# A change to a kernel

A Trainium2 kernel in Tile. Each change is traced through the code before it is run; then its result is given, and at the end why.

## The inputs

From the reference program:

~~~python
D_MODEL = 1024
BATCH = 1
SEQ = 4096
DEPTH = 1
DEC_BATCH = 8
DEC_SEQ = 8
PAST_LEN = 4096
PAGE_SIZE = 128
HEAD_DIM = 64
ATTN_HEADS = D_MODEL // 128
KV_HEADS = max(1, ATTN_HEADS // 4)
Q_PER_KV = ATTN_HEADS // KV_HEADS
ATTN_DIM = ATTN_HEADS * HEAD_DIM
KV_DIM = KV_HEADS * HEAD_DIM
WINDOW = 128
ATTN_BLOCK = WINDOW
MEM_HEADS = 4
MEM_DIM = MEM_HEADS * HEAD_DIM
N_MEM = 256
CONV_DIM = D_MODEL - ATTN_DIM - MEM_DIM
CONV_W = 3
CONV_BUF = CONV_W - 1
MIX_DIM = CONV_DIM + ATTN_DIM + MEM_DIM
IN_DIM = 4 * CONV_DIM + 2 * ATTN_DIM + 2 * KV_DIM + 2 * MEM_DIM
RMS_EPS = 1e-6
kernel_name = "hymba_conv_swa_sink_memxattn_step"
_drawn_inputs = setup_inputs
def setup_inputs(seed: int = 0) -> dict:
    key = jax.random.key(seed)
    ks = jax.random.split(key, 20)
    f32 = jnp.float32
    nrm = lambda k, shp, sc: jax.random.normal(k, shp, f32) * sc
    return {
        "x_prompt": nrm(ks[0], (BATCH, SEQ, D_MODEL), 1.0),
        "x_sample": nrm(ks[1], (DEC_BATCH, DEC_SEQ, D_MODEL), 1.0),
        "mem_prompt": nrm(ks[2], (BATCH, N_MEM, D_MODEL), 1.0),
        "cache_win_k": nrm(ks[3], (DEPTH, DEC_BATCH, WINDOW, KV_HEADS, HEAD_DIM), 1.0),
        "cache_win_v": nrm(ks[4], (DEPTH, DEC_BATCH, WINDOW, KV_HEADS, HEAD_DIM), 1.0),
        "state_conv": nrm(ks[5], (DEPTH, DEC_BATCH, CONV_BUF, CONV_DIM), 1.0),
        "cache_mem_k": nrm(ks[6], (DEPTH, DEC_BATCH, N_MEM, MEM_HEADS, HEAD_DIM), 1.0),
        "cache_mem_v": nrm(ks[7], (DEPTH, DEC_BATCH, N_MEM, MEM_HEADS, HEAD_DIM), 1.0),
        "norm_pre": 1.0 + nrm(ks[8], (DEPTH, D_MODEL), 0.05),
        "norm_post": 1.0 + nrm(ks[9], (DEPTH, D_MODEL), 0.05),
        "norm_mem": 1.0 + nrm(ks[10], (DEPTH, D_MODEL), 0.05),
        "w_in": nrm(ks[11], (DEPTH, D_MODEL, IN_DIM), D_MODEL ** -0.5),
        "conv_w": nrm(ks[12], (DEPTH, CONV_W, CONV_DIM), CONV_W ** -0.5),
        "attn_sinks": nrm(ks[13], (DEPTH, ATTN_HEADS), 0.5),
        "w_mem_kv": nrm(ks[14], (DEPTH, D_MODEL, 2 * MEM_DIM), D_MODEL ** -0.5),
        "w_out": nrm(ks[15], (DEPTH, MIX_DIM, D_MODEL), MIX_DIM ** -0.5),
    }
def setup_inputs(seed=0):
    import zlib
    import numpy as np
    out = dict(_drawn_inputs(seed))
    spreads = {}
    factors = {'attn_sinks': 8.0}
    for name, (base, spread) in spreads.items():
        noise = np.random.default_rng([zlib.crc32(name.encode()), seed]).standard_normal(out[name].shape)
        drawn = base * np.exp(spread * noise) if base else spread * noise
        out[name] = jnp.asarray(drawn.astype(out[name].dtype))
    for name, factor in factors.items():
        out[name] = (out[name] * factor).astype(out[name].dtype)
    return out
~~~

## The kernel

This version passes the check below. Parts that the changes do not touch are left out, as marked.

~~~python
from contextlib import ExitStack
import concourse.bass as bass
import concourse.tile as tile
from concourse import mybir
from concourse.masks import make_identity
from concourse._compat import with_exitstack
F32 = mybir.dt.float32
F32R = mybir.dt.float32r
U8 = mybir.dt.uint8
AF = mybir.ActivationFunctionType
ALU = mybir.AluOpType
AX = mybir.AxisListType
P = 128
D = 1024
KT = D // P
KH = KT // 2
HD = 64
NS = 64
NB = 8
NT = 4096 + NS
HW = 260
NBLK = NT // (2 * HW)
CT = 256
NCH = 4096 // CT
EPS = 1e-6
SCALE = 0.125
NEG = -3.0e38
PRODUCTS = (("A11", "B11"), ("A12", "B21"), ("S2", "T2"), ("S3", "T3"), ("S1", "T1"), ("S4", "B22"), ("A22", "T4"))
NP_ = len(PRODUCTS)
PHASES = (((8, 9), (14, 15), (16, 17), (12, 13)), ((0, 1), (2, 3), (4, 5), (6, 7)), ((10, 11), (18, 19), (20, 21)))
PLAIN_BLOCKS = 2
def f(ap):
    return ap.bitcast(F32)
@with_exitstack
def hybrid_layer(ctx: ExitStack, tc: tile.TileContext, a: dict):
    nc = tc.nc
    TE, V, S, G, DMA = nc.tensor, nc.vector, nc.scalar, nc.gpsimd, nc.sync
    const = ctx.enter_context(tc.tile_pool(name="const", bufs=1))
    tiny = ctx.enter_context(tc.tile_pool(name="tiny", bufs=3))
    gpre = const.tile([P, KT], F32, name="gpre")
    S.dma_start(gpre, a["gpre"])
    ident = const.tile([P, P], F32, name="ident")
    make_identity(nc, ident)
    ones = const.tile([P, P], F32, name="ones")
    G.memset(ones, 1.0)
    mhalf = const.tile([P, 8], F32, name="mhalf")
    G.memset(mhalf, -0.5)
    gmem = const.tile([P, KT], F32, name="gmem")
    convw = const.tile([P, 2, 3], F32, name="convw")
    zs = const.tile([P, 14, NS], F32, name="zs")
    diag = const.tile([P, 2 * HW], F32, name="mix_s")
    mix_s = diag[:, : 8 * NS].rearrange("p (k n) -> p k n", n=NS)
    rowd = [tc.dram_tile([2 * HW], F32, name=f"rowd{b}") for b in range(NBLK)]
    hd = [{o: tc.dram_tile([P, KH, HW], F32, name=f"hd{b}_{o}") for o in ("B12", *(o for _, o in PRODUCTS))}
          for b in range(NBLK)]
# ... lines 56 to 59 left out
    wa = ctx.enter_context(tc.tile_pool(name="wa", bufs=3 * NP_))
    pa = ExitStack()
    wb_stack = ExitStack()
    wb = wb_stack.enter_context(tc.tile_pool(name="wb", bufs=NP_, side="right"))
    psa = ExitStack()
    place = ctx.enter_context(tc.tile_pool(name="place", bufs=1)).tile([P, 2, KH, HW], F32, name="place")
    hxp = pa.enter_context(tc.tile_pool(name="hx", bufs=4))
    hp = pa.enter_context(tc.tile_pool(name="hp", bufs=2))
# ... lines 68 to 70 left out
    def z_pool(where, name, w=2):
        return where.enter_context(tc.tile_pool(name=name, bufs=1))
    def open_phase(ph):
        nonlocal tp, natp, pa2, pa1
        if ph == 0:
            z = [z_pool(kept_z, f"z{n}") for n in range(4)]
            natp = own.enter_context(tc.tile_pool(name="nat", bufs=2))
# ... lines 78 to 82 left out
        else:
            tp = own.enter_context(tc.tile_pool(name="t2", bufs=6))
            z = [z_pool(own, n) for n in ("z8", "z9", "y0", "y1", "z10", "y2")]
            zp[2], zp[1] = [z[0], z[1], z[4]], [z[2], z[3], z[5]]
        if ph < 2:
            tp = own.enter_context(tc.tile_pool(name=f"t{ph}", bufs=(7, 9)[ph]))
        if ph != 1:
            psa.close()
            pa2 = psa.enter_context(tc.tile_pool(name=f"pa{ph}", bufs=2, space=bass.MemoryType.PSUM))
            if ph == 2:
                pa1 = psa.enter_context(tc.tile_pool(name="pa1", bufs=1, space=bass.MemoryType.PSUM))
    tp = natp = pa2 = pa1 = None
    def accumulator(i, w, name):
        if w == 2:
            return pa2.tile([P, 2, 512], F32, tag="xy"[i % 2], name=name, bufs=2 if pa1 is None else 1)
        return pa1.tile([P, 1, 512], F32, tag="xy"[i % 2], name=name)
    def z_tile(w, name):
        pool = zp[w].pop(0)
        used[w].append(pool)
        return pool.tile([P, w, 2, HW], F32, tag="z", name=name)
    def z_done(order):
        for w in zp:
            zp[w] += [used[w][i] for i in order if i < len(used[w])]
            used[w] = []
    late = []
    def flush():
        for fn in late:
            fn()
        late.clear()
    store_queue = [G]
    def store(dst, src):
        if store_queue[0] is G:
            G.dma_start(dst, src)
        else:
            late.append(lambda: DMA.dma_start(dst, src))
    def temp(name):
        return tp.tile([P, 2 * HW if 1 in zp else 2 + 2 * HW], F32, tag="t", name=name)
    def w_slot(qi, name):
        return (wa if qi < 3 else wb).tile([P, 2, 512], F32R, tag="w", name=name)
    def w_raw(pair, o):
        return a["w_in"][pair[int(o[1]) - 1]][:, 512 * (int(o[2]) - 1) : 512 * int(o[2])]
    def w_split(w, raw):
        copy = S.copy(w[:, 0], raw)
        if store_queue[0] is DMA:
            tc.keep_in_program_order(copy)
        V.tensor_tensor(w[:, 1], raw, f(w[:, 0]), op=ALU.subtract)
    def w_load(ph, qi, o, queue=DMA):
        pair = PHASES[ph][qi]
        raw = temp(f"wr{ph}_{qi}{o}")[:, :512]
        queue.dma_start(raw, w_raw(pair, o) if o[0] == "A" else sd[pair][o])
        return raw
# ... lines 134 to 151 left out
    def to_dram(pair):
        sd[pair] = {}
        def keep(o, t):
            sd[pair][o] = tc.dram_tile([P, 512], F32, name=f"sd{pair[0]}{o}")
            store(sd[pair][o], t)
        return keep
    def x_tile(ph, b, o):
        kept = () if ph + b == 0 else ("B11", "B21") if (ph, b) == (0, 1) else ("B12", "B22")
        return place[:, kept.index(o)] if o in kept else hxp.tile([P, KH, HW], F32, tag="hx", name=f"x{ph}_{b}{o}")
    def x_load(ph, b, o, parts=KH):
        kh, g0 = int(o[1]) - 1, (2 * b + int(o[2]) - 1) * HW
        t = x_tile(ph, b, o)
        g = g0
        while g < g0 + HW:
            src, off, n = (a["xt0"], g, 320) if g < 320 else (a["xt"][(g - 320) // 384], (g - 320) % 384, 384)
            w = min(n - off, g0 + HW - g)
            for k in range(0, KH, parts):
                DMA.dma_start(t[:, k : k + parts, g - g0 : g - g0 + w], src[:, KH * kh + k : KH * kh + k + parts, off : off + w])
            g += w
        return t
    RG = 104
    rows = {}
    nat, sq, after_nat = {}, [0], [14]
    row_loads, row_spreads = [], {}
    def rows_load(b, again=False):
        rows[b] = (temp(f"rb{b}")[:, : 2 * HW] if again else natp.tile([P, 2 * HW], F32, tag="rb", name=f"rb{b}"))
        DMA.dma_start(rows[b], rowd[b].partition_broadcast(P))
    def row_load(j):
        if j < 5 * NBLK:
            g = RG * j - NS
            if 2 <= j < 10 or 12 <= j < 14:
                t = (wa if j < 7 or j == 12 else wb).tile([P, 2, 512], F32, tag="w", name=f"nat{j}")
                t = nat[j] = t.rearrange("p a n -> p (a n)")
            else:
                t = nat[j] = natp.tile([P, D], F32, tag="nat", name=f"nat{j}")
# ... lines 187 to 191 left out
    def row_step():
# ... lines 193 to 196 left out
        if i == 0:
            nat["r"] = tiny.tile([P, 8], F32, tag="r", name=f"r{b}", bufs=3)
# ... lines 199 to 204 left out
        if i == 4:
# ... lines 206 to 212 left out
            if b > 0:
                row_spreads[b] = 4
    def rows_diag():
        for i in range(5):
            V.tensor_scalar(diag[:RG, RG * i : RG * (i + 1)], ident[:RG, :RG], nat["factors"][:RG, i : i + 1], None, op0=ALU.mult)
    def rows_product(b):
        acc = pa2.tile([P, 2, 512], F32, tag="y", name=f"rows_y{b}", bufs=2)[:, :, :HW]
        for half in range(2):
            TE.matmul(acc[:, half], ones[:RG], diag[:RG, HW * half : HW * half + HW], start=True, stop=True)
        rows[b] = natp.tile([P, 2 * HW], F32, tag="rb", name=f"rb{b}")
        S.copy(rows[b].rearrange("p (a n) -> p a n", a=2), acc)
    def row_queue():
        for j in row_loads:
            row_load(j)
        row_loads.clear()
        for b in [b for b, n in row_spreads.items() if n == 1]:
            rows_load(b)
        for b in list(row_spreads):
            row_spreads[b] -= 1
            if row_spreads[b] == 0:
                del row_spreads[b]
    def gain_of(o, k):
        kk = KH * (int(o[1]) - 1) + k
        return gpre[:, kk : kk + 1]
    def gain(x, o):
        for k in range(KH):
            S.mul(x[:, k], x[:, k], gain_of(o, k))
    def scale(x, b, o):
        rb = rows[b][:, HW * (int(o[2]) - 1) : HW * int(o[2])]
        V.tensor_tensor(x, x, rb.unsqueeze(1).to_broadcast([P, KH, HW]), op=ALU.mult)
        if b >= PLAIN_BLOCKS or o != "B12":
            store(hd[b][o], x)
    def t_sum(ph, b, o):
        ops = xs[ph, b]
        if o in ("T1", "T2"):
            ops[o] = hxp.tile([P, KH, HW], F32, tag="hx", name=f"x{ph}_{b}{o}")
            x, y = ("B12", "B11") if o == "T1" else ("B22", "T1")
        else:
            x, y = ("B22", "B12") if o == "T3" else ("B21", "T2")
            ops[o] = ops["B12"] if o == "T3" else ops["B21"]
        ins = V.tensor_tensor(ops[o], ops[x], ops[y], op=ALU.subtract)
        if ph == 1:
            if store_queue[0] is DMA:
                tc.keep_in_program_order(ins)
            store(hd[b][o], ops[o])
    def split(src, name):
        hi = hp.tile([P, KH, HW], F32R, tag="hi", name=f"hi{name}")
        lo = hp.tile([P, KH, HW], F32R, tag="lo", name=f"lo{name}")
        S.copy(hi, src)
        V.tensor_tensor(lo, src, f(hi), op=ALU.subtract)
        return hi, lo
    def product(w, h, bank, first=True, last=True):
        i = 0
        for k in range(KH):
            ks = slice(k * P, (k + 1) * P)
            for l, r in ((w[:, 0, ks], h[0][:, k]), (w[:, 0, ks], h[1][:, k]), (w[:, 1, ks], h[0][:, k])):
                TE.matmul(bank[:, :HW], l, r, start=first and i == 0, stop=last and i == 3 * KH - 1)
                i += 1
# ... lines 271 to 289 left out
    def flat(z):
        return z.rearrange("p a n -> p (a n)")
    def tokens(b):
        return slice(2 * HW * b, 2 * HW * (b + 1))
# ... lines 294 to 307 left out
    def finish_v(b, z):
        t = temp(f"v{b}")[:, : 2 * HW]
        S.copy(t, flat(z))
        if b == 0:
            S.copy(zs[:, 5, :], t[:, :NS])
        if b == NBLK - 1:
            store(a["o_vp"], t[:, 2 * HW - P :])
        store(vd[:, tokens(b)], t)
    def finish_gate(b, z, idx, zsi):
        z = flat(z)
        th = temp(f"th{b}_{idx}")[:, : 2 * HW]
        S.activation(th, z, AF.Tanh, scale=0.5)
        V.scalar_tensor_tensor(th, th, 1.0, z, op0=ALU.add, op1=ALU.mult)
        if b == 0:
            V.tensor_copy(zs[:, zsi, :], th[:, :NS])
        store(md[idx, :, tokens(b)], th)
    ub_prev, us_of = [None, None], []
    def us_load():
        for ct in range(2):
            us_of.append(tiny.tile([P, NB, 10], F32, tag="us", name=f"us{ct}", bufs=2))
            DMA.dma_start(us_of[ct][:, :, 0:2], a["convst"][ct])
    def finish_conv_gate(b, ct, zg):
        zg = flat(zg)
        th = temp(f"cth{b}_{ct}")[:, : 2 * HW]
        S.activation(th, zg, AF.Tanh, scale=0.5)
        V.scalar_tensor_tensor(zg, th, 1.0, zg, op0=ALU.add, op1=ALU.mult)
    def finish_conv(b, ct, zc, zh, zg, zb):
# ... lines 335 to 349 left out
        ub_prev[ct] = tiny.tile([P, 2], F32, tag=f"tail{ct}", name=f"tail{b}_{ct}", bufs=2)
# ... lines 351 to 353 left out
        acc = temp(f"cacc{b}_{ct}")[:, :n]
# ... lines 355 to 370 left out
        jobs = []
# ... lines 372 to 394 left out
    def h_load(i):
        if i < len(steps) and steps[i][0] == 2:
            ph, b, p = steps[i]
            o = PRODUCTS[p][1]
            t = hxp.tile([P, KH, HW], F32, tag="hx", name=f"x{ph}_{b}{o}")
            DMA.dma_start(t, hd[b][o])
            xs.setdefault((ph, b), {})[o] = t
    def h_split(i):
        if i < len(steps):
            ph, b, p = steps[i]
            o = PRODUCTS[p][1]
            hs[i] = split(xs[ph, b][o], f"{ph}_{b}{o}")
    def x_of(ph, b, o, parts=KH):
        if ph == 0 or b < PLAIN_BLOCKS:
            t = x_load(ph, b, o, parts)
        else:
            t = x_tile(ph, b, o)
            DMA.dma_start(t, hd[b][o])
        xs.setdefault((ph, b), {})[o] = t
    def x_gain(ph, b, o):
        if ph == 0 or b < PLAIN_BLOCKS:
            gain(xs[ph, b][o], o)
    def x_scale(ph, b, o):
        if ph == 0 or b < PLAIN_BLOCKS:
            scale(xs[ph, b][o], b, o)
    def x_ready(ph, b, o):
        x_gain(ph, b, o)
        x_scale(ph, b, o)
    def next_block(ph, b, p):
        nph, nb = (ph, b + 1) if b + 1 < NBLK else (ph + 1, 0)
        load = lambda o: lambda: x_of(nph, nb, o)
        ready = lambda o: lambda: x_ready(nph, nb, o)
        jobs = []
        if nph < 2:
            jobs += {0: "B11", 3: "B21 B12", 4: "B22"} .get(p, "").split() if ph == 0 else \
                    {0: "B11", 3: "B21", 4: "B12", 5: "B22"}.get(p, "").split()
            jobs = [load(o) for o in jobs]
        if ph == 0:
            jobs.insert(0, row_queue)
            if 1 <= p < 6:
                jobs.append(row_step)
        if p == 1 and nph == 1 and nb < PLAIN_BLOCKS:
            jobs.append(lambda: rows_load(nb, nb > 0))
        if nph < 2:
            jobs += [ready(o) for o in {4: "B11", 5: "B21 B12", 6: "B22"}.get(p, "").split()]
            if p == 6:
                jobs.append(lambda: t_sum(nph, nb, "T1"))
        return jobs
    PLAIN = (("A21", "B11", "x"), ("A11", "B11", "y"), ("A22", "B21", "x"), ("A12", "B21", "y"),
             ("A21", "B12", "x"), ("A11", "B12", "y"), ("A22", "B22", "x"), ("A12", "B22", "y"))
    raw0, zz, pending, h0, kept = {}, {}, {}, {}, {}
    def x_split(b, o, meanwhile=lambda: None):
        x = xs[0, b][o]
        h0[b, o] = hi, lo = [hp.tile([P, KH, HW], F32R, tag=n, name=f"{n}0_{b}{o}") for n in ("hi", "lo")]
        for k in range(KH):
            if k == 1:
                meanwhile()
            g = gain_of(o, k)
            S.mul(hi[:, k], x[:, k], g)
            V.scalar_tensor_tensor(lo[:, k], x[:, k], g, f(hi[:, k]), op0=ALU.mult, op1=ALU.subtract)
    def first_w(o, *qs):
        for q in qs or range(4):
            raw0[q, o] = w_load(0, q, o, S if o == "A21" else DMA)
    def first_fill(o, q, raw=None):
        ws[0, q, o] = w_slot(q, f"w0_{q}{o}")
        w_split(ws[0, q, o], raw0.pop((q, o)) if raw is None else raw)
    def first_sums(q, k):
        def again(o):
            t, w = temp(f"wa{q}{o}")[:, :512], ws[0, q, o]
            V.tensor_tensor(t, f(w[:, 0]), f(w[:, 1]), op=ALU.add)
            return t
# ... lines 466 to 475 left out
            V.tensor_tensor(t12, t12, again("S2") if q == 3 else kept[q, "S2"], op=ALU.subtract)
    def first_fills(q, *os):
        for o in os:
            first_fill(o, q, kept[q, o])
    def z_rows(b, row):
        def one(z):
            z = z.rearrange("p a b n -> p a (b n)")
            V.tensor_tensor(z, z, rows[b].unsqueeze(1).to_broadcast([P, 2, 2 * HW]), op=ALU.mult)
        return [lambda z=zz[b][q][row]: one(z) for q in range(2)]
    def plain_jobs(b, s):
        gains = lambda b, *os: [lambda o=o: x_gain(0, b, o) for o in os]
        scales = lambda b, *os: [lambda o=o: x_scale(0, b, o) for o in os]
        parts = lambda b, o: [lambda: x_split(b, o)]
        fill = lambda o: [lambda q=q: first_fill(o, q) for q in range(4)]
        sums = lambda q, k: [lambda: first_sums(q, k)]
        fills = lambda q, *os: [lambda o=o: first_fills(q, o) for o in os]
        done = lambda b, row: finish(0, b, zz[b], row)
        row = [row_step]
        return {
            (0, 0): lambda: [*fill("A11"), *parts(0, "B21")],
            (0, 1): lambda: fill("A22"),
            (0, 2): lambda: [*fill("A12"), *parts(0, "B12"), *row],
            (0, 3): lambda: [*sums(0, 0), *row, *sums(0, 1), *fills(0, "S2"), *row],
            (0, 4): lambda: [*parts(0, "B22"), *fills(0, "S3", "S1"), *row, *fills(0, "S4"), *row],
            (0, 5): lambda: [*sums(1, 0), *row, *sums(1, 1), *fills(1, "S2", "S3"), *row],
            (0, 6): lambda: [*parts(1, "B11"), *row, *fills(1, "S1", "S4"), *sums(3, 0), *row],
            (0, 7): lambda: [*row, *fills(3, "S2", "S3"), lambda: rows_diag()],
            (1, 0): lambda: [*parts(1, "B21"), *row, *row, lambda: rows_product(0), *z_rows(0, 1)],
            (1, 1): lambda: [*z_rows(0, 0), *done(0, 1), *row, *row],
            (1, 2): lambda: [*parts(1, "B12"), *done(0, 0), *fills(3, "S1"), *row],
            (1, 3): lambda: [*sums(2, 0), *row],
            (1, 4): lambda: [*parts(1, "B22"), lambda: rows_diag(), *gains(2, "B11"), lambda: rows_product(2), *sums(2, 1),
                             *fills(2, "S2"), *row],
            (1, 5): lambda: [*fills(2, "S3", "S1", "S4"), *gains(2, "B21"), *scales(2, "B11"), *row],
            (1, 6): lambda: [*gains(2, "B12"), *scales(2, "B21", "B12"), *row],
            (1, 7): lambda: [lambda: h_split(0), *gains(2, "B22"), *scales(2, "B22"), lambda: t_sum(0, 2, "T1"), *row,
                             *z_rows(1, 1)],
        }[b, s]()
    def plain_loads(b, s):
# ... lines 515 to 519 left out
        if (b, s) == (0, 1):
            first_w("A12")
        for nb, o in {(0, 1): [(0, "B12")], (0, 2): [(0, "B22")], (0, 3): [(1, "B11")], (0, 4): [(1, "B21")],
                      (0, 6): [(1, "B12")], (0, 7): [(1, "B22")], (1, 2): [(2, "B11")], (1, 3): [(2, "B21")],
                      (1, 4): [(2, "B12")], (1, 5): [(2, "B22")]}.get((b, s), ()):
            x_of(0, nb, o)
        row_queue()
# ... lines 527 to 547 left out
    in_order.enter_context(tc.manual_schedule(engines={mybir.EngineType.PE, mybir.EngineType.DVE, mybir.EngineType.SP,
                                                       mybir.EngineType.Activation, mybir.EngineType.Pool}))
    x_of(0, 0, "B11", 2)
    first_w("A21")
    S.mul(tiny.tile([P, 8], F32, tag="mx", name="table"), mhalf, 1.0)
# ... lines 553 to 555 left out
    for _ in range(9):
# ... lines 557 to 567 left out
    pending[0] = [*ends[:2], *z_rows(1, 0), *ends[2:]]
    ends = finish(0, 1, zz[1], 0)
    pending[1], pending[2] = ends[:3], ends[3:]
    pending[3] = [lambda: first_sums(3, 1), lambda: first_fills(3, "S4")]
    right = ctx.enter_context(ExitStack())
    mem_stack = ExitStack()
    mss = const.tile([P, 4], F32, name="mss")
    third = {}
    def third_start():
        keep = right.enter_context(tc.tile_pool(name="memkv", bufs=1, side="right"))
        third["mk"] = keep.tile([P, 2, 4, 256], F32R, name="mk")
        third["mkv"] = keep.tile([P, 2, 512], F32, name="mkv")
        third["vt"] = keep.tile([P, P], F32, name="vt")
        sink, nsink = (keep.tile([P, 8], F32, name=n) for n in ("sink", "nsink"))
        third["sink"], third["nsink"] = sink, nsink
        wmask = third["wmask"] = keep.tile([P, 2, P], U8, name="wmask")
        negs = third["negs"] = keep.tile([P, 2, P], F32, name="negs")
# ... lines 585 to 589 left out
        third["pre"] = right.enter_context(tc.tile_pool(name="pre", bufs=1, side="right"))
        third["mem"] = mem_stack.enter_context(tc.tile_pool(name="mem", bufs=3, side="right"))
        third["ps"] = psa.enter_context(tc.tile_pool(name="psm", bufs=2, space=bass.MemoryType.PSUM))
        tc.keep_in_program_order(DMA.dma_start(gmem, a["gmem"]))
    def mem_load(k):
        xm = third["mem"].tile([P, 256], F32, tag="xm", name=f"xm{k}")
        DMA.dma_start(xm, a["memt"][:, k, :])
        wm = third["mem"].tile([P, 512], F32, tag="wm", name=f"wm{k}")
        DMA.dma_start(wm, a["wmem"][:, k, :])
        third[k] = xm, wm
    def mem_rows(i):
        m, c = divmod(i, 2)
        third["rows", i] = t = temp(f"mnat{i}")[:, :512]
        DMA.dma_start(t, a["mem_n"][m * P : (m + 1) * P, 512 * c : 512 * c + 512])
    def mem_row_sums(i):
        t = third.pop(("rows", i))
        tc.keep_in_program_order(S.activation(t, t, AF.Square, accum_out=mss[:, i : i + 1]))
    def mem_rms():
        V.tensor_tensor(mss[:, 0:4:2], mss[:, 0:4:2], mss[:, 1:4:2], op=ALU.add)
        V.tensor_scalar(mss[:, 0:4:2], mss[:, 0:4:2], 1.0 / D, EPS, op0=ALU.mult, op1=ALU.add)
        G.tensor_tensor(mss[:, 0:4:2], mss[:, 0:4:2], mhalf[:, 0:2], op=ALU.pow)
    def mem_product(k):
        if k == 0:
            third["acc"] = [third["ps"].tile([P, 512], F32, tag="m", name=f"mem_acc{m}") for m in range(2)]
        xm, wm = third.pop(k)
        xs = temp(f"xs{k}")[:, :512].bitcast(F32R).rearrange("p (a n) -> p a n", a=2)
        wh = third["mem"].tile([P, 512], F32R, tag="wh", name=f"wh{k}", bufs=1)
# ... lines 617 to 626 left out
    def mem_out():
        for m in range(2):
            o = third["mkv"][:, m, :]
            V.tensor_scalar(o, third["acc"][m], mss[:, 2 * m : 2 * m + 1], None, op0=ALU.mult)
            store(a["o_memk"][m * P : (m + 1) * P, :], o[:, 0:256])
            store(a["o_memv"][m * P : (m + 1) * P, :], o[:, 256:512])
    def mem_keys():
        mk, mkv = third["mk"], third["mkv"]
        t = third["ps"].tile([P, 512], F32, tag="m", name="mkt").rearrange("p (j m k) -> p j m k", j=2, m=2)
# ... lines 636 to 647 left out
        jobs = []
# ... lines 649 to 669 left out
    def first_chunk():
        mem_stack.close()
        third["work"] = mem_stack.enter_context(tc.tile_pool(name="work", bufs=5, side="right"))
        chunk_load(0)
        chunk = chunks[0]
        chunk.load_mix()
        third["chunk"] = pieces = [lambda: chunk.values(None)]
        for left, right_, both in chunk.pairs():
            pieces += [lambda u=u, n=n: [next(u, None) for _ in range(n)] for n in (2, 1) for u in (left, right_)] + [both]
# ... lines 679 to 681 left out
    raws = {}
    def next_load(nph, q, o, dst=None):
        if dst is None:
            raws[q, o] = w_load(nph, q, o)
        else:
            raws[q, o] = dst
            DMA.dma_start(dst, w_raw(PHASES[nph][q], o) if o[0] == "A" else sd[PHASES[nph][q]][o])
    def next_fill(nph, q, o):
        ws[nph, q, o] = w_slot(q, f"w{nph}_{q}{o}")
        w_split(ws[nph, q, o], raws.pop((q, o)))
    def next_loads(o, rows_place=False):
        jobs = []
        for h in range(2):
            def pair(h=h):
                t = natp.tile([P, D], F32, tag="nat", name=f"wn{h}{o}") if rows_place else None
                for j in range(2):
                    next_load(1, 2 * h + j, o, t[:, 512 * j : 512 * j + 512] if rows_place else None)
            jobs.append(pair)
        return jobs
    def next_fills(o):
        return [lambda q=q: next_fill(1, q, o) for q in range(4)]
    wo, wo_raw = [[None, None] for _ in range(KT)], {}
    def wo_load(j):
        h, k = divmod(j, KT)
        wo_raw[j] = temp(f"wor{j}")[:, :512]
        DMA.dma_start(wo_raw[j], a["w_out"][k][:, 512 * h : 512 * h + 512])
    def wo_split(j):
        h, k = divmod(j, KT)
        wo[k][h] = wa.tile([P, 2, 512], F32R, tag="w", name=f"wo{k}_{h}")
        w_split(wo[k][h], wo_raw.pop(j))
    last = NBLK - 1
    SWITCH = {(0, last - 1, 6): lambda: next_loads("A11", True),
              (0, last, 1): lambda: [*next_fills("A11"), *next_loads("A12"), *next_loads("S2", True)],
              (0, last, 3): lambda: [*next_fills("A12"), *next_fills("S2"), *next_loads("S3")],
              (0, last, 5): lambda: next_fills("S3"),
              (1, 0, 0): lambda: next_loads("S1"),
              (1, 0, 1): lambda: next_loads("S4"),
              (1, 0, 3): lambda: [*next_fills("S1"), *next_loads("A22")],
              (1, 0, 4): lambda: next_fills("S4"),
              (1, 0, 5): lambda: next_fills("A22")}
    def input_projection():
        for i, (ph, b, p) in enumerate(steps):
# ... lines 724 to 742 left out
            jobs = list(pending.pop(i, ()))
            if ph < 2 and p < 3:
                jobs.insert(0, lambda: t_sum(ph, b, f"T{p + 2}"))
            if ph < 2:
                jobs += next_block(ph, b, p)
            if (ph, b, p) == (0, last, 2):
                jobs.append(us_load)
            if ph == 2:
                jobs += third_jobs(b, p)
            if (ph, b) in sums_at and p in (2, 3, 4):
                jobs.append(lambda pair=sums_at[ph, b], k=p - 2: w_sums(pair, k, sums_to[pair]))
            if i > 0 and steps[i - 1][0] == 1 and steps[i - 1][1] == NBLK - 1:
                o = PRODUCTS[steps[i - 1][2]][0]
                for q in range(len(PHASES[2])):
                    jobs.append(lambda q=q, o=o: next_load(2, q, o))
                    pending.setdefault(i + 1, []).append(lambda q=q, o=o: next_fill(2, q, o))
            if ph == 2 and b == last and p > 0:
                for j in ((0, 1, 2), (3, 4, 5), (6, 7, 8), (9, 10), (11, 12, 13), (14, 15))[p - 1]:
                    jobs.append(lambda j=j: wo_load(j))
                    pending.setdefault(i + 1, []).append(lambda j=j: wo_split(j))
# ... lines 763 to 769 left out
            for q in quads:
                w = min(2, len(quads) - q // 2 * 2)
                if q % 2 == 0:
                    if p < 2:
                        zz[b][q // 2][1 - p] = z_tile(w, f"z{ph}_{b}_{q}_{1 - p}")
                    acc = accumulator(i, w, f"c{ph}_{b}_{q}_{p}")
                product(ws[ph, q, PRODUCTS[p][0]], hs[i], acc[:, q % 2])
                if q % 2 == w - 1:
                    evict(p, acc, *zz[b][q // 2])
# ... lines 779 to 784 left out
            if p >= 5:
                ends = finish(ph, b, zz[b], p - 5)
                now = 2 if ph == 0 and b < NBLK - 1 else 1 if ph == 1 and b == 0 else len(ends)
                pending.setdefault(i + 1, []).extend(ends[:now])
                pending.setdefault(i + 2, []).extend(ends[now:])
        for i in sorted(pending):
            for fn in pending[i]:
                fn()
        flush()
    chunks = {}
    def open_attention():
        nonlocal ps, mixp, wp, xp, vp, bp, bq, yp
        own.close()
        mem_stack.close()
        psa.close()
        pa.close()
        ps = {tag: ctx.enter_context(tc.tile_pool(name=f"ps{tag}", bufs=1 if tag == "pv" else 2, space=bass.MemoryType.PSUM))
              for tag in ("z", "t", "pv", "s")}
        vp = ctx.enter_context(tc.tile_pool(name="vp", bufs=5, side="right"))
        yp = ctx.enter_context(tc.tile_pool(name="yp", bufs=2, side="right"))
        bq = att.enter_context(tc.tile_pool(name="bq", bufs=1))
        wp = att.enter_context(tc.tile_pool(name="wp", bufs=2))
        xp = att.enter_context(tc.tile_pool(name="xp", bufs=2))
        bp = att.enter_context(tc.tile_pool(name="bp", bufs=1))
        mixp = att.enter_context(tc.tile_pool(name="mixp", bufs=1))
        late = att.enter_context(tc.tile_pool(name="late", bufs=1))
        third["neg"] = late.tile([P, 4, 192], F32, name="sneg")
        third["scol"] = late.tile([P, 2], F32, name="scol")
        DMA.dma_start(third["neg"], a["smask"])
        DMA.dma_start(third["scol"][:, 0:1], a["sinkcol"])
    ps = mixp = wp = xp = vp = bp = bq = yp = None
    att = ctx.enter_context(ExitStack())
    def psum(tag, name):
        if ps is None:
            return third["ps"].tile([P, 512], F32, tag="m", name=name)
        if tag == "pv":
            return ps[tag].tile([P, 2, 512], F32, tag=tag, name=name)[:, 0]
        return ps[tag].tile([P, 512], F32, tag=tag, name=name)
    def work(pool, shape, tag, name, **kw):
        if ps is None:
            return third["work"].tile(shape, F32, tag="u", name=name)
        return pool.tile(shape, F32, tag=tag, name=name, **kw)
    class Pipe:
        def __init__(self):
            self.waiting, self.due, self.t = [], {}, 0
        def add(self, pair):
            left, right, both = pair
            self.waiting += [(left, None), (right, both)]
        def start(self):
            values, transposes, factors = self.due.pop(self.t, ([], [], []))
            at = lambda n: self.due.setdefault(self.t + n, ([], [], []))
            if self.waiting:
                unit, both = self.waiting.pop(0)
                next(unit)
                at(1)[2].append(unit)
# ... lines 840 to 847 left out
        def drain(self):
            while self.waiting or self.due:
                self.start()
    def both_values(o, left, right):
        n = len(left)
        for i in range(n):
            for half, steps in enumerate((left, right)):
                v, p = steps[i]
                cs = slice(64 * half, 64 * half + 64)
                TE.matmul(o[cs], v[:, cs], p, start=i == 0, stop=i == n - 1, tile_position=(0, 64 * half))
    class Chunk:
        def __init__(self, c):
            self.c = c
            self.t0 = NS + CT * c
            self.ts = slice(self.t0, self.t0 + CT)
        def pool(self, q=False):
            return third["pre"] if self.c == 0 or self.c % 2 else bq if q else bp
        def load_keys(self):
            c, t0 = self.c, self.t0
            self.kst = self.pool().tile([P, 4, P + CT], F32R, tag="k", name=f"kst{c}")
            lo = P if c == 0 else 0
            if c == 0:
                G.memset(f(self.kst[:, :, 0:P]), 0.0)
            for kvh in range(2):
                for half in range(2):
                    G.dma_start(self.kst[half * 64 : half * 64 + 64, 2 * kvh : 2 * kvh + 2, lo:],
                                  qd[:, 0, kvh * 64 : kvh * 64 + 64, t0 - P + lo : t0 + CT].rearrange("a p n -> p a n"))
            self.vT = self.pool().tile([P, CT], F32, tag="vT", name=f"vT{c}")
            DMA.dma_start(self.vT, vd[:, self.ts])
        def load_queries(self):
            self.q = self.pool(True).tile([P, 12, CT], F32R, tag="q", name=f"q{self.c}")
            for part in range(2):
                for hh in range(2):
                    half = hh if part == 0 else 1 - hh
                    G.dma_start(self.q[half * 64 : half * 64 + 64, hh::2, :],
                                  qd[part, 1:7, hh * 64 : hh * 64 + 64, self.ts].rearrange("j p n -> p j n"))
        def load_mix(self):
            if self.c % 3 == 0:
                self.mix = place.rearrange("p a k n -> p (a k n)")[:, : KT * CT].rearrange("p (k n) -> p k n", k=KT)
            else:
                self.mix = (yp if self.c % 3 == 2 else mixp).tile([P, KT, CT], F32, tag="mix", name=f"mix{self.c}", bufs=1)
            DMA.dma_start(self.mix, md[:, :, self.ts].rearrange("k p n -> p k n"))
        def values(self, vt_prev):
            self.vts = [vt_prev]
            for i in range(2):
                t = psum("t", f"vtp{self.c}_{i}")
                TE.transpose(t[:, 0:P], self.vT[:, i * P : i * P + P], ident)
                if self.c == 0:
                    vt = third["vt"] if i else third["work"].tile([P, P], F32, tag="v", name="vt0_0", bufs=1)
                else:
                    vt = vp.tile([P, P], F32, tag="v", name=f"vt{self.c}_{i}")
                S.mul(vt, t[:, 0:P], 0.5)
                self.vts.append(vt)
        def pairs(self):
            w, x = [self.window_pair(i) for i in range(2)], [self.cross_pair(i) for i in range(2)]
            return [w[0], x[0], w[1], x[1]]
        def cross_pair(self, j):
            pts = [[], []]
            def both():
                o = psum("pv", f"xo{self.c}_{j}")[:, :CT]
                both_values(o, *([(third["mkv"][:, kt, 256 + j * P : 256 + (j + 1) * P], pts[hh][kt]) for kt in range(2)]
                                 for hh in range(2)))
                gate = self.mix[:, 2 + j, :]
                V.tensor_tensor(gate, gate, o, op=ALU.mult)
            return *(self.cross_unit(2 * j + hh, pts[hh]) for hh in range(2)), both
        def cross_unit(self, h, pts):
            c, nb = self.c, CT // P
            q = self.q[:, h]
            p = work(xp, [P, nb, 256], "p", f"xp{c}_{h}")
            mx, nm, den, rd = (tiny.tile([P, 4], F32, tag=n, name=f"x{n}{c}_{h}") for n in ("mx", "nm", "den", "rd"))
            s = psum("s", f"xs{c}_{h}").rearrange("p (b k) -> p b k", b=nb)
            for i in range(nb):
                for part in range(2):
# ... lines 921 to 929 left out
            yield 1
            pt = work(xp, [P, 2, CT], "xpt", f"xpt{c}_{h}")
            for kt in range(2):
                t = psum("t", f"xt{c}_{h}_{kt}")
                for i in range(nb):
                    TE.transpose(t[:, i * P : (i + 1) * P], p[:, i, kt * P : (kt + 1) * P], ident)
                (S.copy if kt else V.tensor_copy)(pt[:, kt], t[:, :CT])
                pts.append(pt[:, kt])
        def window_pair(self, i):
            steps = [[], []]
            def both_halves():
                o = ps["pv"].tile([P, 2, 512], F32, tag="pv", name=f"wo{self.c}_{i}")[:, :, :256]
                o = o.rearrange("p a (h q) -> p a h q", h=4)
                for n in range(2):
                    for kvh in range(2):
                        cs = slice(64 * kvh, 64 * kvh + 64)
                        v, p3 = steps[kvh][n]
                        TE.matmul(o[cs, n], v[:, cs], p3[:, :, 64 * n : 64 * n + 64], start=True, stop=False,
                                  tile_position=(0, 64 * kvh))
                for n in range(2):
                    for kvh in range(2):
                        cs, rs = slice(64 * kvh, 64 * kvh + 64), slice(64 - 64 * n, 128 - 64 * n)
                        v, p3 = steps[kvh][n]
                        TE.matmul(o[cs, 1 - n], v[rs, cs], p3[rs, :, 64 - 64 * n : 128 - 64 * n], start=False, stop=True,
                                  tile_position=(64 - 64 * n, 64 * kvh))
                gate = self.mix[:, 4:8, i * P : i * P + P].rearrange("p h (a q) -> p a h q", a=2)
                V.tensor_tensor(gate, gate, o, op=ALU.mult)
            def both():
                o = psum("pv", f"wo{self.c}_{i}")
                both_values(o, *steps)
                gate = self.mix[:, 4:8, i * P : i * P + P]
                V.tensor_tensor(gate, gate, o.rearrange("p (h q) -> p h q", h=4), op=ALU.mult)
            return *(self.window_unit(i, kvh, steps[kvh]) for kvh in range(2)), both if self.c == 0 else both_halves
        def window_unit(self, i, kvh, steps):
# ... lines 964 to 975 left out
            mx = tiny.tile([P, 4], F32, tag="mx", name=f"wmx{b}_{kvh}")
            V.tensor_reduce(mx, sm, axis=AX.X, op=ALU.max)
            nm = tiny.tile([P, 4], F32, tag="nm", name=f"wnm{b}_{kvh}")
            V.scalar_tensor_tensor(nm, mx, -SCALE, third["nsink"][:, 4 * kvh : 4 * kvh + 4], op0=ALU.mult, op1=ALU.min)
            es = tiny.tile([P, 4], F32, tag="es", name=f"wes{b}_{kvh}")
            V.tensor_tensor(es, nm, third["sink"][:, 4 * kvh : 4 * kvh + 4], op=ALU.add)
            S.activation(es, es, AF.Exp)
            den = tiny.tile([P, 4], F32, tag="den", name=f"wden{b}_{kvh}")
# ... lines 984 to 987 left out
            rd = tiny.tile([P, 4], F32, tag="rd", name=f"wrd{b}_{kvh}")
# ... lines 989 to 1006 left out
    def chunk_load(c):
        if c < NCH:
            chunks[c] = Chunk(c)
            chunks[c].load_queries() if c == 2 else chunks[c].load_keys()
            chunks[c].load_keys() if c == 2 else chunks[c].load_queries()
    def transpose_to(dst, srcs, name):
        t = psum("t", name)
        off = 0
        for s_, r in srcs:
            TE.transpose(t[:r, off : off + P], s_, ident)
            off += P
        S.copy(dst, t[: srcs[0][1], :off])
    def sample_mem(bh):
        nb = NB // 2
        big = (bq, third["pre"])[bh].tile([P, 12, CT], F32, tag="q", name=f"sq{bh}")
        km, (p, on, pt) = big[:, 0:8].rearrange("p (a b) n -> p a b n", a=2), (big[:, i] for i in (8, 9, 10))
        qb = big[:, 11].rearrange("p (j b c) -> p j b c", j=2, b=nb)
        vm = (mixp, yp)[bh].tile([P, KT, CT], F32, tag="mix", name=f"svm{bh}", bufs=1).rearrange("p (a b) n -> p a b n", a=2)
# ... lines 1025 to 1040 left out
        mx, nm, den, rd = (tiny.tile([P, 4], F32, tag=n, name=f"sm{n}{bh}") for n in ("mx", "nm", "den", "rd"))
# ... lines 1042 to 1070 left out
    def sample_window():
        keys = bp.tile([P, 4, P + CT], F32, tag="k", name="skc").rearrange("p a n -> p (a n)")
# ... lines 1073 to 1076 left out
        msk = bp.tile([P, 4 * CT], U8, tag="vT", name="smask")[:, : 4 * 192].rearrange("p (a n) -> p a n", a=4)
# ... lines 1078 to 1087 left out
        values = third["pre"].tile([P, 4, P + CT], F32, tag="k", name="svc").rearrange("p a n -> p (a n)")
        vc = values[:, : NB * P].rearrange("p (b k) -> p b k", b=NB)
        DMA.dma_start(vc, a["cwv"])
        vn = vp.tile([P, P], F32, tag="v", name="svn")[:64]
        transpose_to(vn, [(zs[:, 5, :], 64)], "svnt")
        sms = [wp.tile([P, 4, P], F32, tag="sm", name=f"ssm{half}").rearrange("p a n -> p (a n)")[:, : 2 * 192] for half in range(2)]
# ... lines 1094 to 1106 left out
        mx = tiny.tile([P, 4], F32, tag="mx", name="swmx")
# ... lines 1108 to 1110 left out
        nm = tiny.tile([P, 4], F32, tag="nm", name="swnm")
        V.tensor_scalar(nm, mx, -SCALE, scol[:, 1:2], op0=ALU.mult, op1=ALU.min)
        es = tiny.tile([P, 4], F32, tag="es", name="swes")
        S.activation(es, nm, AF.Exp, bias=scol[:, 0:1])
        den = tiny.tile([P, 4], F32, tag="den", name="swden")
# ... lines 1116 to 1118 left out
        rd = tiny.tile([P, 4], F32, tag="rd", name="swrd")
# ... lines 1120 to 1123 left out
        pt = wp.tile([P, 512], F32, tag="pt", name="swpt")
        transpose_to(pt, [(sm[i][:, 0:P], P) for i in range(4)], "swt0")
        ptn = wp.tile([P, 512], F32, tag="pv", name="swptn")[:64]
# ... lines 1127 to 1145 left out
    class Block:
        def __init__(self, b):
            self.b, self.m = b, NS if b == 32 else P
        def load(self):
            b, m = self.b, self.m
            self.xr = yp.tile([P, D], F32, tag="xr", name=f"xr{b}")
            DMA.dma_start(self.xr[:m], a["x_s"] if b == 32 else a["x_p"][b * P : (b + 1) * P, :])
        def split(self):
            parts = lambda n: wa.tile([P, 2, 512], F32R, tag="w", name=n).rearrange("p a (b n) -> p (a b) n", n=P)
            b = self.b
            if b == 32:
                hi = mixp.tile([P, KT, CT], F32R, tag="mix", name="mh_s", bufs=1)[:, :, :P]
                S.copy(hi[:, :, 0:NS], mix_s)
                V.tensor_tensor(hi[:, :, NS:P], mix_s, f(hi[:, :, 0:NS]), op=ALU.subtract)
                self.hl = [hi]
                return
            src = chunks[b // 2].mix[:, :, (b % 2) * P : (b % 2) * P + P]
            hi, lo = parts(f"mh{b}"), parts(f"ml{b}")
            S.copy(hi, src)
            V.tensor_tensor(lo, src, f(hi), op=ALU.subtract)
            self.hl = [hi, lo]
        def run(self, last, start, split, starts):
            b, m = self.b, self.m
            yn = yp.tile([P, D], F32, tag="yn", name=f"yn{b}", bufs=1)
            dst = a["o_ys"] if b == 32 else a["o_yp"][b * P : (b + 1) * P, :]
            st = tiny.tile([P, 4], F32, tag="ms", name=f"yst{b}")
# ... lines 1172 to 1206 left out
    gpost = wa.tile([P, 2, 512], F32, tag="w", name="gpost").rearrange("p a n -> p (a n)")
# ... lines 1208 to 1222 left out
    def run(i, start, starts=(2, 6)):
        def split():
            if i + 1 < len(blocks) and blocks[i + 1].b != 32:
                blocks[i + 1].split()
        if i != 1:
            split()
        if i + 2 < len(blocks):
            blocks[i + 2].load()
        if blocks[i].b == 32:
            blocks[i].split()
        blocks[i].run(i == len(blocks) - 1, start, split if i == 1 else lambda: None, starts)
# ... lines 1234 to 1239 left out
    def late_start():
        start()
        for stage in sample_at.get(quarter[0], ()):
            next(stage, None)
        quarter[0] += 1
# ... lines 1245 to 1247 left out
        for _ in stage:
# ... lines 1249 to 1252 left out
_OUTS = {
# ... lines 1254 to 1257 left out
def _layout(np, i):
    x_p = i["x_prompt"][0]
    x_s = i["x_sample"].reshape(64, 1024)
    def tr(x):
        return x.T.reshape(8, 128, -1).transpose(1, 0, 2)
# ... lines 1263 to 1280 left out
    rows = np.concatenate([cat(256), 768 + cat(256)] + [256 + q for q in pair])
# ... lines 1282 to 1289 left out
    o["sinkcol"] = np.tile(np.repeat(i["attn_sinks"][0], 8), 2).reshape(128, 1)
# ... lines 1291 to 1300 left out
    row = np.arange(128)
# ... lines 1302 to 1309 left out
def kernel(**inputs):
# ... lines 1311 to 1318 left out
    for name, arr in lay.items():
        arrays[f"in_{name}"] = arr
        args[name] = nc.dram_tensor(f"in_{name}", arr.shape, _mybir.dt.from_np(arr.dtype), kind="ExternalInput").ap()
    for name, shape in _OUTS.items():
        args[name] = nc.dram_tensor(name, shape, _mybir.dt.float32, kind="ExternalOutput").ap()
# ... lines 1324 to 1328 left out
    def new_rows(i):
        return kn[:, i].reshape(2, 64, 8, 8).transpose(2, 3, 0, 1)
# ... lines 1331 to 1345 left out
~~~

## The check

Each version is built for the chip and then run in the instruction-level simulator with its race detector on. The run must end, and the outputs must be finite and agree with the reference within bounds. A version can fail by a data race, a semaphore race, a deadlock, NaN or inf, wrong values, a read of memory that it has not written, or a refusal by the build. The simulator fills memory that was never written with NaN and refuses most reads of bytes that still belong to an earlier tile. Tile gives a tile its slot at its first write; tiles of one tag take their slots in the order in which the code first writes them, while other ready work may be reordered; a deadlock over slots is found when the kernel is built.

## Change 1, to the kernel above

~~~diff
--- before.py
+++ after.py
@@ -88,14 +88,18 @@
             tp = own.enter_context(tc.tile_pool(name=f"t{ph}", bufs=(7, 9)[ph]))
         if ph != 1:
             psa.close()
-            pa2 = psa.enter_context(tc.tile_pool(name=f"pa{ph}", bufs=2, space=bass.MemoryType.PSUM))
-            if ph == 2:
-                pa1 = psa.enter_context(tc.tile_pool(name="pa1", bufs=1, space=bass.MemoryType.PSUM))
+            bank = lambda name, bufs: psa.enter_context(tc.tile_pool(name=name, bufs=bufs, space=bass.MemoryType.PSUM))
+            if ph == 0:
+                pa2 = bank("pa0", 2)
+            else:
+                third["ps"] = bank("psm", 2)
+                pa1 = {(tag, w): bank(f"p{tag}{w}", 1) for tag, w in (("y", 2), ("x", 2), ("x", 1), ("y", 1))}
     tp = natp = pa2 = pa1 = None
     def accumulator(i, w, name):
-        if w == 2:
-            return pa2.tile([P, 2, 512], F32, tag="xy"[i % 2], name=name, bufs=2 if pa1 is None else 1)
-        return pa1.tile([P, 1, 512], F32, tag="xy"[i % 2], name=name)
+        tag = "xy"[i % 2]
+        if pa1 is None:
+            return pa2.tile([P, 2, 512], F32, tag=tag, name=name, bufs=2)
+        return pa1[tag, w].tile([P, w, 512], F32, tag="c", name=name)
     def z_tile(w, name):
         pool = zp[w].pop(0)
         used[w].append(pool)
@@ -215,8 +219,10 @@
     def rows_diag():
         for i in range(5):
             V.tensor_scalar(diag[:RG, RG * i : RG * (i + 1)], ident[:RG, :RG], nat["factors"][:RG, i : i + 1], None, op0=ALU.mult)
+    def rows_bank(b):
+        rows[b] = accumulator(1, 2, f"rows_y{b}")[:, :, :HW]
     def rows_product(b):
-        acc = pa2.tile([P, 2, 512], F32, tag="y", name=f"rows_y{b}", bufs=2)[:, :, :HW]
+        acc = rows[b]
         for half in range(2):
             TE.matmul(acc[:, half], ones[:RG], diag[:RG, HW * half : HW * half + HW], start=True, stop=True)
         rows[b] = natp.tile([P, 2 * HW], F32, tag="rb", name=f"rb{b}")
@@ -431,12 +437,15 @@
             jobs = [load(o) for o in jobs]
         if ph == 0:
             jobs.insert(0, row_queue)
-            if 1 <= p < 6:
+            if 1 <= p < 4:
                 jobs.append(row_step)
         if p == 1 and nph == 1 and nb < PLAIN_BLOCKS:
             jobs.append(lambda: rows_load(nb, nb > 0))
         if nph < 2:
             jobs += [ready(o) for o in {4: "B11", 5: "B21 B12", 6: "B22"}.get(p, "").split()]
+        if ph == 0 and 4 <= p < 6:
+            jobs.append(row_step)
+        if nph < 2:
             if p == 6:
                 jobs.append(lambda: t_sum(nph, nb, "T1"))
         return jobs
@@ -500,14 +509,14 @@
             (0, 5): lambda: [*sums(1, 0), *row, *sums(1, 1), *fills(1, "S2", "S3"), *row],
             (0, 6): lambda: [*parts(1, "B11"), *row, *fills(1, "S1", "S4"), *sums(3, 0), *row],
             (0, 7): lambda: [*row, *fills(3, "S2", "S3"), lambda: rows_diag()],
-            (1, 0): lambda: [*parts(1, "B21"), *row, *row, lambda: rows_product(0), *z_rows(0, 1)],
+            (1, 0): lambda: [*parts(1, "B21"), *row, *row, lambda: rows_bank(0), lambda: rows_product(0), *z_rows(0, 1)],
             (1, 1): lambda: [*z_rows(0, 0), *done(0, 1), *row, *row],
             (1, 2): lambda: [*parts(1, "B12"), *done(0, 0), *fills(3, "S1"), *row],
-            (1, 3): lambda: [*sums(2, 0), *row],
-            (1, 4): lambda: [*parts(1, "B22"), lambda: rows_diag(), *gains(2, "B11"), lambda: rows_product(2), *sums(2, 1),
+            (1, 3): lambda: sums(2, 0),
+            (1, 4): lambda: [*row, *parts(1, "B22"), *gains(2, "B11"), *sums(2, 1), lambda: rows_diag(), lambda: rows_bank(2),
                              *fills(2, "S2"), *row],
-            (1, 5): lambda: [*fills(2, "S3", "S1", "S4"), *gains(2, "B21"), *scales(2, "B11"), *row],
-            (1, 6): lambda: [*gains(2, "B12"), *scales(2, "B21", "B12"), *row],
+            (1, 5): lambda: [lambda: rows_product(2), *fills(2, "S3", "S1"), *gains(2, "B21"), *fills(2, "S4"), *row],
+            (1, 6): lambda: [*scales(2, "B11"), *gains(2, "B12"), *scales(2, "B21", "B12"), *row],
             (1, 7): lambda: [lambda: h_split(0), *gains(2, "B22"), *scales(2, "B22"), lambda: t_sum(0, 2, "T1"), *row,
                              *z_rows(1, 1)],
         }[b, s]()
@@ -589,7 +598,6 @@
         G.memset(negs, NEG)
         third["pre"] = right.enter_context(tc.tile_pool(name="pre", bufs=1, side="right"))
         third["mem"] = mem_stack.enter_context(tc.tile_pool(name="mem", bufs=3, side="right"))
-        third["ps"] = psa.enter_context(tc.tile_pool(name="psm", bufs=2, space=bass.MemoryType.PSUM))
         tc.keep_in_program_order(DMA.dma_start(gmem, a["gmem"]))
     def mem_load(k):
         xm = third["mem"].tile([P, 256], F32, tag="xm", name=f"xm{k}")
@@ -703,7 +711,7 @@
     wo, wo_raw = [[None, None] for _ in range(KT)], {}
     def wo_load(j):
         h, k = divmod(j, KT)
-        wo_raw[j] = temp(f"wor{j}")[:, :512]
+        wo_raw[j] = third["work"].tile([P, 512], F32, tag="u", name=f"wor{j}")
         DMA.dma_start(wo_raw[j], a["w_out"][k][:, 512 * h : 512 * h + 512])
     def wo_split(j):
         h, k = divmod(j, KT)
@@ -756,10 +764,10 @@
                 for q in range(len(PHASES[2])):
                     jobs.append(lambda q=q, o=o: next_load(2, q, o))
                     pending.setdefault(i + 1, []).append(lambda q=q, o=o: next_fill(2, q, o))
-            if ph == 2 and b == last and p > 0:
-                for j in ((0, 1, 2), (3, 4, 5), (6, 7, 8), (9, 10), (11, 12, 13), (14, 15))[p - 1]:
+            if ph == 2 and b == last:
+                for j in ((0, 1, 2), (3, 4), (5, 6, 7), (8, 9), (10, 11, 12), (13, 14, 15), ())[p]:
                     jobs.append(lambda j=j: wo_load(j))
-                    pending.setdefault(i + 1, []).append(lambda j=j: wo_split(j))
+                    pending.setdefault(i + 2, []).append(lambda j=j: wo_split(j))
                 if p == 4:
                     jobs.append(blocks[0].split)
             if (ph, b, p) in SWITCH:
@@ -799,7 +807,7 @@
         psa.close()
         pa.close()
         ps = {tag: ctx.enter_context(tc.tile_pool(name=f"ps{tag}", bufs=1 if tag == "pv" else 2, space=bass.MemoryType.PSUM))
-              for tag in ("z", "t", "pv", "s")}
+              for tag in ("s", "t", "z", "pv")}
         vp = ctx.enter_context(tc.tile_pool(name="vp", bufs=5, side="right"))
         yp = ctx.enter_context(tc.tile_pool(name="yp", bufs=2, side="right"))
         bq = att.enter_context(tc.tile_pool(name="bq", bufs=1))
@@ -899,12 +907,19 @@
                 S.mul(vt, t[:, 0:P], 0.5)
                 self.vts.append(vt)
         def pairs(self):
-            w, x = [self.window_pair(i) for i in range(2)], [self.cross_pair(i) for i in range(2)]
+            w = [self.window_pair(i) for i in range(2)]
+            x = [self.cross_pair(i, [both for _, _, both in w]) for i in range(2)]
+            if self.c:
+                w = [(left, right, lambda: None) for left, right, _ in w]
             return [w[0], x[0], w[1], x[1]]
-        def cross_pair(self, j):
+        def cross_pair(self, j, band_values):
             pts = [[], []]
             def both():
-                o = psum("pv", f"xo{self.c}_{j}")[:, :CT]
+                if self.c:
+                    band_values[j]()
+                    o = self.o[:, 0, CT:]
+                else:
+                    o = psum("pv", f"xo{self.c}_{j}")[:, :CT]
                 both_values(o, *([(third["mkv"][:, kt, 256 + j * P : 256 + (j + 1) * P], pts[hh][kt]) for kt in range(2)]
                                  for hh in range(2)))
                 gate = self.mix[:, 2 + j, :]
@@ -938,8 +953,8 @@
         def window_pair(self, i):
             steps = [[], []]
             def both_halves():
-                o = ps["pv"].tile([P, 2, 512], F32, tag="pv", name=f"wo{self.c}_{i}")[:, :, :256]
-                o = o.rearrange("p a (h q) -> p a h q", h=4)
+                self.o = ps["pv"].tile([P, 2, 512], F32, tag="pv", name=f"wo{self.c}_{i}")
+                o = self.o[:, :, :256].rearrange("p a (h q) -> p a h q", h=4)
                 for n in range(2):
                     for kvh in range(2):
                         cs = slice(64 * kvh, 64 * kvh + 64)
~~~

### Trace

1. Hunks in order.
 - `open_phase`: phase 2 PSUM becomes `psm` (2 banks), `py2`, `px2`, `px1`, `py1`; `third["ps"]` is set here. `accumulator` picks `pa1[tag, w]`, tag "c".
 - `rows_bank` splits off from `rows_product`: `rows[b]` first holds a PSUM slice of tag "y".
 - `next_block`: `row_step` at p 4 and 5 moves behind the `ready` jobs.
 - `plain_jobs`: (1,0) calls `rows_bank(0)`; the (1,3) row moves to (1,4); `rows_product(2)` moves to (1,5); the B11 scale moves to (1,6).
 - `third_start`: its `psm` line goes.
 - `wo_load`: raw tile from `third["work"]`, tag "u", instead of `temp`; new distribution, splits two steps later.
 - `open_attention`: order of the PSUM pools.
 - `pairs`, `cross_pair`, `window_pair`: for c > 0 the window product runs in the cross pair's `both`, and the cross output takes `self.o[:, 0, CT:]`.

2. PSUM space in phase 2. `psm` is 2 × 2 KiB, the `w == 2` pools are 2 banks each, the `w == 1` pools 1 each: 2+2+2+1+1 = 8 banks, exactly PSUM. Is `third` bound when `open_phase` uses it? Phase 0 takes the branch `pa2 = bank("pa0", 2)` and never touches `third`; `third = {}` runs before phase 2 begins. Could `third_start` have needed `psm` earlier? Phase 0's x and y tags at two slots of two banks filled all 8 banks until `psa.close()`, so the former pool could only open after that close. The new opening is no later. In `open_attention`, s, t, z at 2 and `pv` at one two-bank slot again make 8.

3. `accumulator` in phase 0: `pa1 is None`, so the tile is still `[P, 2, 512]` from `pa2`, two slots. In phase 2, three quads give w = 2 then w = 1, each with a key in `pa1`; one slot per tag and width as before.

4. `rows_bank(0)` then `rows_product(0)` sit next to each other in (1,0). `acc = rows[b]` is read before `rows[b]` is rebound to the `rb` tile, so the matmuls go to PSUM and `S.copy` reads the same slice. HW = 260 fp32 fits one bank per half.

5. `rows_product(2)` at (1,5): can it starve for a "y" slot? In `PLAIN`, y accumulates over s = 1 and 3, then over s = 5 and 7. Two quad pairs hold both y slots in each span. The old place, s = 4, lay between spans; the new one lies inside s = 5. The slot comes at the first write, so `rows_bank(2)` in (1,4) reserves nothing. If the row matmul comes before the second pair's first matmul, the order is acc0, rows, acc1 (or rows first); acc1 waits for `S.copy` of rows, which follows directly on its engine, so it progresses. If it came after both pairs were written, PE would stand on a slot that only s = 7 frees: deadlock. `rows_product(2)` is the very first job of (1,5). How `plain_block` interleaves jobs with products is left out, so this remains open with the favourable position at the head of the list.

6. Does anything read `rows[2]` while it is a PSUM slice? Between (1,4) and (1,5) come `fills(2, "S2")`, a row step and loads. The readers are `scales(2, ...)`, now all in (1,6). B11 is scaled there, before `h_split(0)` and `t_sum(0, 2, "T1")` in (1,7). Each gain precedes its scale; B21 was gained in (1,5), B12 in (1,6) before its scale. `diag` is written in (1,4) by `rows_diag` and read one step later.

7. Row step count: (0,2) 1, (0,3) 3, (0,4) 5, (0,5) 7, (0,6) 9, (0,7) 10, (1,0) 12, (1,1) 14, (1,2) 15. At five rows per block, block 2's factors end at 15. Formerly (1,3) made 16 and (1,4) 17; now (1,4) makes 16 at its head and 17 at its tail. `rows_diag` still stands after 16 and before 17, and totals agree from (1,4) on. A delayed request for a `nat` load is served by the next `row_queue`; `row_step`'s own lines are left out, but the consumer in (1,5) is after that queue if `plain_loads` goes first.

8. `next_block`: five row steps stay, at p 1 to 5; at 4 and 5 only their order against `ready` changes. `ready` reads `rows[nb]`, loaded at p = 3 by a spread of 4 set earlier, not by this step's row.

9. `wo_load` from "u": tile of 512 fp32, the size of the chunk's `[P, 2, 256]` tiles, so no growth. Five slots. Loads per p: 3, 2, 3, 2, 3, 3. Live after p = 1: 5. At p = 2 pending splits 3 first, then 3 load: 5. p = 3: 5. p = 4: 2+3 = 5. p = 5: splits of 8 and 9, then 10..12 plus 13..15 make 6. So the DMA of 15 waits on SP for the split of 10. That split was put in `pending` for p = 6 at p = 4, ahead of p = 5's `ends`, so it is at the head of p = 6's jobs. Does it need a later SP load? Its raw data, 10, came before 15, and `h_load` past the last step does nothing. The wait resolves.

10. Weight slots: `wa` has 21, filled by 3 quads × 7. Splits accumulated at p = 2..6: 3, 5, 8, 10, 13, plus 2 for `blocks[0].split` at p = 4. Slots freed by finished products: 6, 9, 12, 15, 18. Enough. The last three splits run in the final `sorted(pending)` loop, before `mem_stack.close()`.

11. Does `third["work"]` exist, and does chunk 0 still use "u"? `blocks[0].split` at p = 4 reads `chunks[0].mix`, so `first_chunk` must have opened it well before. Whether some pieces still run in p = 0 to 3 is decided in `third_jobs`, left out; that would compete for five slots.

12. Shared `pv` tile, c > 0. `band_values[j]()` assigns `self.o`, then `o = self.o[:, 0, CT:]` is 256 columns of bank 0, the window using 0..255 of both banks. Does the cross `start=True` harm the window sums? The Trainium skill's PSUM page says `first_mm` clears bits, not data, over the bank and quadrants; the four window groups are already stopped. The halves 0-63 and 64-127 are separate quadrants. VectorE's window gate reads bank 0 while PE's next writes go to that bank: a collision on silicon if unordered, but it is one tensor, and Tile serializes two engines on a bank. That VectorE read also separates the row-tile matmuls from the cross ones.

13. Lifetime of the deferred window operands. Order is w0L, w0R, x0L, x0R, w1L. With x0R started at t = 3 and `yield 1`, factors fall at 4, transposes at 5, values at 6; w1L, started at 4, transposes no earlier than 6. With two `wp` slots, w1L reuses w0L's slot only after x0R's `both`. The tuple `values, transposes, factors` suggests values go first, though those lines are left out. `vp` has five slots: one previous, two current, two next, still enough. For chunk 0, `if self.c` keeps the old path.

14. Weighing: no printed line gives a certain fault. The riskiest new access by data is the cross product in bank 0, closed by `o` being read in `both_halves` before `both_values` in program order with same-bank serialization. The residual risk is slot deadlock, first at `rows_product(2)`, then in the pipe's `pt` tiles and "u". The forecast is a pass, with deadlock at build as the alternative.

Verdict before the run: it passes the check (chance of passing: 69 in 100).

### Result

The version passed the check.

## Why change 1 passed

A near version deadlocked:

~~~text
DeadlockException: Deadlock detected!
Tile nat19_1343 (needed by I-1344, InstDMACopy from kernel.py::195) is waiting for a slot of tag 'nat' of pool 'nat' (bufs=2); all of that tag's slots are held by nat17_1265, nat18_1267.
Tile rows_y2_1322 (needed by I-1323, InstMatmult from kernel.py::225) is waiting for a slot of tag 'x' of pool 'pa0' (bufs=2); all of that tag's slots are held by c0_1_0_4_1190, c0_1_2_4_1231.
If the tiles on a line above must be live at the same time, raise bufs= for their tag or give some of them another tag.
  line 1337, in kernel: with _tile.TileContext(nc) as tc:
~~~

From that version to this one:

~~~diff
--- before.py
+++ after.py
@@ -220,6 +220,8 @@
         for i in range(5):
             V.tensor_scalar(diag[:RG, RG * i : RG * (i + 1)], ident[:RG, :RG], nat["factors"][:RG, i : i + 1], None, op0=ALU.mult)
+    def rows_bank(b):
+        rows[b] = accumulator(1, 2, f"rows_y{b}")[:, :, :HW]
     def rows_product(b):
-        acc = accumulator(1 if b == 0 else 0, 2, f"rows_y{b}")[:, :, :HW]
+        acc = rows[b]
         for half in range(2):
             TE.matmul(acc[:, half], ones[:RG], diag[:RG, HW * half : HW * half + HW], start=True, stop=True)
@@ -508,11 +510,11 @@
             (0, 6): lambda: [*parts(1, "B11"), *row, *fills(1, "S1", "S4"), *sums(3, 0), *row],
             (0, 7): lambda: [*row, *fills(3, "S2", "S3"), lambda: rows_diag()],
-            (1, 0): lambda: [*parts(1, "B21"), *row, *row, lambda: rows_product(0), *z_rows(0, 1)],
+            (1, 0): lambda: [*parts(1, "B21"), *row, *row, lambda: rows_bank(0), lambda: rows_product(0), *z_rows(0, 1)],
             (1, 1): lambda: [*z_rows(0, 0), *done(0, 1), *row, *row],
             (1, 2): lambda: [*parts(1, "B12"), *done(0, 0), *fills(3, "S1"), *row],
             (1, 3): lambda: sums(2, 0),
-            (1, 4): lambda: [*parts(1, "B22"), *row, *gains(2, "B11"), *sums(2, 1), *fills(2, "S2"), *row],
-            (1, 5): lambda: [*fills(2, "S3", "S1"), lambda: rows_diag(), *gains(2, "B21"), lambda: rows_product(2), *fills(2, "S4"),
-                             *row],
+            (1, 4): lambda: [*row, *parts(1, "B22"), *gains(2, "B11"), *sums(2, 1), lambda: rows_diag(), lambda: rows_bank(2),
+                             *fills(2, "S2"), *row],
+            (1, 5): lambda: [lambda: rows_product(2), *fills(2, "S3", "S1"), *gains(2, "B21"), *fills(2, "S4"), *row],
             (1, 6): lambda: [*scales(2, "B11"), *gains(2, "B12"), *scales(2, "B21", "B12"), *row],
             (1, 7): lambda: [lambda: h_split(0), *gains(2, "B22"), *scales(2, "B22"), lambda: t_sum(0, 2, "T1"), *row,
~~~

The easiest place to break was the PSUM slot for `rows_product(2)`, now inside step (1,5). `PLAIN` accumulates "x" over steps 4 and 6 and "y" over 5 and 7; `pa0` has two slots per tag, and two quad pairs fill them.

The near version called `accumulator(1 if b == 0 else 0, ...)`, so `rows_y2` took tag 'x' in (1,5). The message names the holders, `c0_1_0_4_1190` and `c0_1_2_4_1231`: both quad pairs of step 4, which step 6 must still finish. Under `tc.manual_schedule`, which lists PE here, the tensor queue keeps program order, so I-1323 stands before the matmuls that would free its slot. The `nat` line is likely a consequence: the row step that would release `nat17` follows in (1,5).

Here `accumulator(1, 2, f"rows_y{b}")` always gives "y", whose previous pairs ended with step 3. `rows_product(2)` heads (1,5), so its first write can precede a second step-5 pair. `rows_bank(2)` in (1,4) reserves nothing, since the slot comes at the first write, a stated Tile rule. The same "y" call later in (1,5) is not run.

The other changes hold too: eight banks in phase 2, and `scales(2, ...)` only after `rows[2]` is the SBUF copy. The build deadlock gave no program for a chip, and this pass does not settle the chip.

The trace in hindsight. The forecast was right. Step 5 decided it: it found the "y" spans and the deadlock that a product after both pairs would meet, but left the interleaving open because `plain_block` is not printed. The pass settles that, and the near message confirms the mechanism on 'x'.

Step 6 is false in "now all in (1,6)": `*scales(2, "B22")` stands in (1,7), so three of the four scales are in (1,6). The conclusion survives, since (1,7) is later.

Step 7's "block 2's factors end at 15" rests on left-out `row_step` lines, as does step 8's spread timing. By the printed calls, step 8's "p = 3" can hold for block 3 at most: `row_queue` loads on its fourth call after the spread is set, so a row step at p = 5 gives p = 2 of the next block, and none at p = 1 to 5 gives p = 3. That load still precedes `ready` at p = 4. Step 11 rests on `third_jobs`, and step 13's schedule on left-out `Pipe` lines. The pass settles their slot doubts for this build. Steps 9 and 10 recount correctly.

To carry over. When a side product borrows an accumulator tag, list the steps between which that tag's slots are held and place the product's first write outside them, or ahead of the last pair that fills them. The position of the `tile()` call does not reserve a slot.
